# Transposing the V strip on the vector engine, straight from its PSUM bank, instead of through an SBUF copy and tensor-engine transposes

A Trainium2 kernel in raw Bass, reviewed for correctness before it was run.

## The reference

~~~python
import jax, jax.numpy as jnp
from jax import lax
import numpy as np
D_MODEL = 2048
BATCH = 1
SEQ = 128
DEPTH = 2
DEC_BATCH = 1
DEC_SEQ = 256
PAST_LEN = 128
GRID_W = 64
EXPAND = 2
E_MIX = EXPAND * D_MODEL
E_A = E_MIX // 2
E_B = E_MIX - E_A
HEAD_DIM = 128
N_HEADS_A = E_A // HEAD_DIM
NA_ROWS = 8
NA_COLS = 16
NA_QB = 16
NA_KS = NA_QB + NA_COLS
SHORT_CONV = 3
E_C = E_MIX
CONF_CONV = 31
N_EVEN = (DEPTH + 1) // 2
N_ODD = DEPTH // 2
ALPHA = (2.0 * DEPTH) ** 0.25
BETA = (8.0 * DEPTH) ** -0.25
LN_EPS = 1e-5
NEG_BIG = -1e30
kernel_name = "hybrid_natten_shortconv_conformer_dit_step"
def layernorm(x, g, b):
    xf = x.astype(jnp.float32)
    mu = jnp.mean(xf, axis=-1, keepdims=True)
    var = jnp.mean(jnp.square(xf - mu), axis=-1, keepdims=True)
    y = (xf - mu) * lax.rsqrt(var + LN_EPS)
    return (y * g.astype(jnp.float32) + b.astype(jnp.float32)).astype(x.dtype)
def dwconv(x, w):
    k = w.shape[0]
    return lax.conv_general_dilated(
        x, w[:, None, :].astype(x.dtype), window_strides=(1,),
        padding=[(k // 2, k // 2)], dimension_numbers=("NWC", "WIO", "NWC"),
        feature_group_count=x.shape[-1])
def adaln(cond, w_ada, b_ada):
    m = jax.nn.silu(cond) @ w_ada + b_ada
    shift, scale, gate = jnp.split(m, 3, axis=-1)
    return shift, scale, gate
def even_projections(h, w_in):
    return jnp.split(h @ w_in, 8, axis=-1)
def heads(t):
    b, s, _ = t.shape
    return t.reshape(b, s, N_HEADS_A, HEAD_DIM)
def short_conv_branch(bg, cg, xin, gb, conv_w):
    return jax.nn.silu(gb) * bg * dwconv(cg * xin, conv_w)
def context_attention(q, k, v):
    s = jnp.einsum("bqhd,bkhd->bhqk", q, k).astype(jnp.float32) * (HEAD_DIM ** -0.5)
    p = jax.nn.softmax(s, axis=-1).astype(v.dtype)
    o = jnp.einsum("bhqk,bkhd->bqhd", p, v)
    return o.reshape(q.shape[0], q.shape[1], E_A)
def neighbourhood_attention(q, k, v, k_ctx, v_ctx, rpb):
    bsz, t = q.shape[0], q.shape[1]
    rows = t // GRID_W
    kh = min(NA_ROWS, rows)
    ncb = GRID_W // NA_QB
    qg = q.reshape(bsz, rows, ncb, NA_QB, N_HEADS_A, HEAD_DIM)
    kg = k.reshape(bsz, rows, GRID_W, N_HEADS_A, HEAD_DIM)
    vg = v.reshape(bsz, rows, GRID_W, N_HEADS_A, HEAD_DIM)
    r = jnp.arange(rows)
    start_r = jnp.clip(r - kh // 2, 0, rows - kh)
    row_idx = start_r[:, None] + jnp.arange(kh)[None, :]
    c0 = jnp.arange(ncb) * NA_QB
    s_col = jnp.clip(c0 - NA_COLS // 2, 0, GRID_W - NA_KS)
    col_idx = s_col[:, None] + jnp.arange(NA_KS)[None, :]
    kw = kg[:, row_idx[:, :, None, None], col_idx[None, None, :, :]]
    vw = vg[:, row_idx[:, :, None, None], col_idx[None, None, :, :]]
    q_col = c0[:, None] + jnp.arange(NA_QB)[None, :]
    start_c = jnp.clip(q_col - NA_COLS // 2, 0, GRID_W - NA_COLS)
    kc = col_idx[:, None, :]
    valid = (kc >= start_c[:, :, None]) & (kc < start_c[:, :, None] + NA_COLS)
    dr_i = (row_idx - r[:, None]) + (NA_ROWS - 1)
    dc_i = jnp.clip(kc - q_col[:, :, None] + (NA_COLS - 1), 0, 2 * NA_COLS - 2)
    bias = rpb[:, dr_i[:, None, None, :, None], dc_i[None, :, :, None, :]]
    scale = HEAD_DIM ** -0.5
    s_win = jnp.einsum("brnqhd,brinjhd->bhrnqij", qg, kw).astype(jnp.float32) * scale
    s_win = s_win + bias.astype(jnp.float32)[None]
    s_win = jnp.where(valid[:, :, None, :], s_win, NEG_BIG)
    nwin = kh * NA_KS
    s_win = s_win.reshape(s_win.shape[:5] + (nwin,))
    s_ctx = jnp.einsum("brnqhd,blhd->bhrnql", qg, k_ctx).astype(jnp.float32) * scale
    p = jax.nn.softmax(jnp.concatenate([s_win, s_ctx], axis=-1), axis=-1).astype(v.dtype)
    p_win = p[..., :nwin].reshape(p.shape[:5] + (kh, NA_KS))
    p_ctx = p[..., nwin:]
    o = (jnp.einsum("bhrnqij,brinjhd->brnqhd", p_win, vw)
         + jnp.einsum("bhrnql,blhd->brnqhd", p_ctx, v_ctx))
    return o.reshape(bsz, t, E_A)
def even_context(h, w_in, conv_w, w_out):
    q, k, v, ga, bg, cg, xin, gb = even_projections(h, w_in)
    q, k, v = heads(q), heads(k), heads(v)
    o_a = context_attention(q, k, v) * jax.nn.silu(ga)
    o_b = short_conv_branch(bg, cg, xin, gb, conv_w)
    out = jnp.concatenate([o_a, o_b], axis=-1) @ w_out
    return out, k, v
def even_latent(h, k_ctx, v_ctx, w_in, conv_w, rpb, w_out):
    q, k, v, ga, bg, cg, xin, gb = even_projections(h, w_in)
    o_a = neighbourhood_attention(heads(q), heads(k), heads(v), k_ctx, v_ctx, rpb) * jax.nn.silu(ga)
    o_b = short_conv_branch(bg, cg, xin, gb, conv_w)
    return jnp.concatenate([o_a, o_b], axis=-1) @ w_out
def odd_mixer(h, w_in, conv_w, conv_b, ln_g, ln_b, w_out):
    a, b, g = jnp.split(h @ w_in, 3, axis=-1)
    u = a * jax.nn.sigmoid(b)
    u = dwconv(u, conv_w) + conv_b
    u = jax.nn.silu(layernorm(u, ln_g, ln_b))
    return (u * jax.nn.silu(g)) @ w_out
def setup_inputs(seed: int = 0) -> dict:
    key = jax.random.key(seed)
    ks = jax.random.split(key, 24)
    f32 = jnp.float32
    nrm = lambda k, s: jax.random.normal(k, s, f32)
    return {
        "x_prompt": nrm(ks[0], (BATCH, SEQ, D_MODEL)),
        "x_sample": nrm(ks[1], (DEC_BATCH, DEC_SEQ, D_MODEL)),
        "cache_k": nrm(ks[2], (DEC_BATCH, N_EVEN, PAST_LEN, N_HEADS_A, HEAD_DIM)),
        "cache_v": nrm(ks[3], (DEC_BATCH, N_EVEN, PAST_LEN, N_HEADS_A, HEAD_DIM)),
        "c": nrm(ks[4], (DEC_BATCH, D_MODEL)),
        "c_ctx": nrm(ks[5], (D_MODEL,)),
        "w_ada": nrm(ks[6], (DEPTH, D_MODEL, 3 * D_MODEL)) * D_MODEL ** -0.5,
        "b_ada": nrm(ks[7], (DEPTH, 3 * D_MODEL)) * 0.01,
        "ln_g": 1.0 + 0.01 * nrm(ks[8], (DEPTH, D_MODEL)),
        "ln_b": 0.01 * nrm(ks[9], (DEPTH, D_MODEL)),
        "w_in_even": nrm(ks[10], (N_EVEN, D_MODEL, 4 * E_A + 4 * E_B)) * D_MODEL ** -0.5,
        "conv_short_w": nrm(ks[11], (N_EVEN, SHORT_CONV, E_B)) * SHORT_CONV ** -0.5,
        "rpb": 0.02 * nrm(ks[12], (N_EVEN, N_HEADS_A, 2 * NA_ROWS - 1, 2 * NA_COLS - 1)),
        "w_out_even": nrm(ks[13], (N_EVEN, E_MIX, D_MODEL)) * (E_MIX ** -0.5) * BETA,
        "w_in_odd": nrm(ks[14], (N_ODD, D_MODEL, 3 * E_C)) * D_MODEL ** -0.5,
        "conv_conf_w": nrm(ks[15], (N_ODD, CONF_CONV, E_C)) * CONF_CONV ** -0.5,
        "conv_conf_b": 0.01 * nrm(ks[16], (N_ODD, E_C)),
        "ln_conf_g": 1.0 + 0.01 * nrm(ks[17], (N_ODD, E_C)),
        "ln_conf_b": 0.01 * nrm(ks[18], (N_ODD, E_C)),
        "w_out_odd": nrm(ks[19], (N_ODD, E_C, D_MODEL)) * (E_C ** -0.5) * BETA,
    }
def reference(x_prompt, x_sample, cache_k, cache_v, c, c_ctx, w_ada, b_ada, ln_g, ln_b,
              w_in_even, conv_short_w, rpb, w_out_even, w_in_odd, conv_conf_w, conv_conf_b,
              ln_conf_g, ln_conf_b, w_out_odd):
    y_p = x_prompt
    y_s = x_sample
    ks_new, vs_new = [], []
    for l in range(DEPTH):
        sh_c, sc_c, gt_c = adaln(c_ctx, w_ada[l], b_ada[l])
        sh_s, sc_s, gt_s = adaln(c, w_ada[l], b_ada[l])
        sh_s, sc_s, gt_s = sh_s[:, None, :], sc_s[:, None, :], gt_s[:, None, :]
        h_p = y_p * (1.0 + sc_c) + sh_c
        h_s = y_s * (1.0 + sc_s) + sh_s
        if l % 2 == 0:
            e = l // 2
            o_p, k_p, v_p = even_context(h_p, w_in_even[e], conv_short_w[e], w_out_even[e])
            o_s = even_latent(h_s, cache_k[:, e], cache_v[:, e], w_in_even[e], conv_short_w[e],
                              rpb[e], w_out_even[e])
            ks_new.append(k_p)
            vs_new.append(v_p)
        else:
            o = l // 2
            o_p = odd_mixer(h_p, w_in_odd[o], conv_conf_w[o], conv_conf_b[o], ln_conf_g[o],
                            ln_conf_b[o], w_out_odd[o])
            o_s = odd_mixer(h_s, w_in_odd[o], conv_conf_w[o], conv_conf_b[o], ln_conf_g[o],
                            ln_conf_b[o], w_out_odd[o])
        y_p = layernorm(ALPHA * y_p + gt_c * o_p, ln_g[l], ln_b[l])
        y_s = layernorm(ALPHA * y_s + gt_s * o_s, ln_g[l], ln_b[l])
    new_k = jnp.stack(ks_new, axis=1)
    new_v = jnp.stack(vs_new, axis=1)
    return (y_p, y_s, new_k, new_v)
_drawn_inputs = setup_inputs
def setup_inputs(seed=0):
    import zlib
    import numpy as np
    out = dict(_drawn_inputs(seed))
    spreads = {}
    factors = {'cache_k': 4.48,
     'cache_v': 4.059,
     'b_ada': 5.251,
     'ln_g': 12.908,
     'ln_b': 12.911,
     'rpb': 200.0,
     'conv_conf_b': 23.292,
     'ln_conf_g': 200.0,
     'ln_conf_b': 200.0}
    for name, (base, spread) in spreads.items():
        noise = np.random.default_rng([zlib.crc32(name.encode()), seed]).standard_normal(out[name].shape)
        drawn = base * np.exp(spread * noise) if base else spread * noise
        out[name] = __import__('jax').numpy.asarray(drawn.astype(out[name].dtype))
    for name, factor in factors.items():
        out[name] = (out[name] * factor).astype(out[name].dtype)
    return out
~~~

## The kernel before

This version passed the check below.

Parts that the change does not touch are left out, as marked.

~~~python
from contextlib import ExitStack
import concourse.bass as bass
from concourse import mybir
ALU = mybir.AluOpType
ACT = mybir.ActivationFunctionType
AX_X = mybir.AxisListType.X
F32 = mybir.dt.float32
F32R = mybir.dt.float32r
ds = bass.ds
P = 128
D = 2048
KD = D // P
TC, TL = 128, 256
T = TC + TL
E_MIX = 4096
KE = E_MIX // P
HEADS = 16
GRID_W = 64
ROWS = TL // GRID_W
NA_ROWS, NA_COLS = 8, 16
N_DR = 2 * ROWS - 1
SKEW_W = 2 * GRID_W
RPB_R, RPB_C = 2 * NA_ROWS - 1, 2 * NA_COLS - 1
SCALE = float(P) ** -0.5
TAPS = 31
HALO = TAPS // 2
ALPHA = 4.0 ** 0.25
LN_EPS = 1e-5
SLAB_K = 8
RING = 4
SCRATCH = 22 * 1024 + 512
PARAMS = {}
# ... lines 33 to 37 left out
N_PARAMS = _at
class Phase:
# ... lines 40 to 61 left out
    def a(self, i, k):
        return self.a0 + k + i * self.na
    def used(self, i, s):
        return self.w(i, self.weights.index((s, self.parts - 1))) + 1 + RING
    def bank(self, i, s):
# ... lines 67 to 75 left out
CHUNK = 4 * P
PARTS = 8
GROUPS = KD // 4
MAPS = [(j, a, q) for j in range(GROUPS) for a in range(2) for q in range(PARTS)]
MAP_RING = 10
PAIRS = [[(0, 0), (1, 0)], [(2, 0), (3, 0)], [(0, 1), (1, 1)], [(2, 1), (3, 1)]]
PAIRS += [[(4, 0), (4, 1)], [(5, 0), (5, 1)], [(6, 0), (7, 0)], [(6, 1), (7, 1)]]
BESIDE = [0, 2, 2, 2, 2, 0, 0, 0]
# ... lines 84 to 89 left out
AHEAD = 6
FIRST_PAIRS = [[(0, 0), (1, 0)], [(2, 0), (3, 0)], [(4, 0), (5, 0)], [(0, 1), (1, 1)], [(2, 1), (3, 1)], [(4, 1), (5, 1)]]
FIRST_PAIRS += PAIRS[6:]
FIRST = Phase(None, 1, [("w", s, q) for pair in FIRST_PAIRS for s, q in pair])
FIRST_SLOTS = list(range(AHEAD)) * 2 + list(range(RING))
EVEN = Phase(FIRST, HEADS, _order, first=1)
TOP_FREE = EVEN.w(HEADS - 1, 2 * 7 - 1) + 1 + RING
LOAD_WITH_MAPS = {15: (0, 1), 17: (2,), 19: (3,), 23: (4,), 25: (5,), 41: (6,), 43: (7,), 45: (8,), 49: (9,), 55: (10,),
                  59: (11,)}
X_WITH_MAPS = {11 + 16 * j: j for j in range(GROUPS)}
RAW_IN_START = 12
OUT_SLABS = [("w", s, q) for q in range(4) for s in range(4)]
LATE_CHUNK = HEADS - 1
# ... lines 103 to 106 left out
WITH_GATE = (1, 2, 4, 5, 7)
# ... lines 108 to 113 left out
RAMP = [(k, t) for t in range(6) for k in range(3)] + [(0, 6), (0, 7)] + [(k, t) for t in (6, 7) for k in (1, 2)]
# ... lines 115 to 121 left out
ODD_TAIL = len(_order)
# ... lines 123 to 126 left out
ODD = Phase(OUT0, 1, _order)
ODD_STRIP = {name: s for s, name in enumerate(ODD_STRIPS)}
ODD_LAST = [ODD.weights.index((s, 1)) for s in range(ODD.nstrips)]
PAIRS_ODD = ODD.nw // 2
NORM_FROM = ODD_TAIL // 2 + 5
NORM = {NORM_FROM + n: range(4 * n, 4 * n + 4) for n in range(KE // 4)}
SPLIT = {PAIRS_ODD - 2 + n: range(4 * n, 4 * n + 4) for n in range(KE // 4)}
# ... lines 134 to 136 left out
EVEN_SECTIONS = [2, 1, 0, 3, 5, 6, 4, 7]
V_, K_, Q_, GA_, CG_, XIN_, BG_, GB_ = range(8)
ADDED = {}
# ... lines 140 to 142 left out
POOLED = KD - 1
CALLS = (POOLED, KE - 2, POOLED)
BEFORE = (0, KD, KD + KE)
CLEARED = (1, 2 + POOLED, 3 + POOLED + KE - 2)
CENTERED_BY_DVE = (0, 2, 4, 6, 8, 10)
CENTERED_BY_POOL = tuple(t for t in range(KD) if t not in CENTERED_BY_DVE)
CENTERED_EARLY = (0, 2)
AFFINE_BY_DVE = (6, 11, 15)
AFFINE_BY_ACT = tuple(t for t in range(KD) if t not in AFFINE_BY_DVE)
# ... lines 152 to 164 left out
def program(nc, xT, w_ada, w_in_even, w_out_even, w_in_odd, w_out_odd, params, conf_w, rpb,
            cache_k, cache_v, mask, ident, yT, new_k, new_v):
    ctx = ExitStack()
    with ctx:
        sb = lambda name, shape, dt=F32: nc.alloc_sbuf_tensor(name, [P] + shape, dt)
        sem = lambda name: ctx.enter_context(nc.semaphore(name))
# ... lines 171 to 196 left out
        mod_next = sb("mod_next", [2, KD, 2])
        eyes = sb("eye", [P + 2])
        eye, pick = eyes[:, 0:P], eyes[:, P:P + 2]
        ones = sb("ones", [P])
        at, _ = arena("blocks", 4 * T * 4)
# ... lines 202 to 210 left out
        rstd = placed("rstd", [T], F32, at + T * 4)
        square = [placed(f"square{e}", [T], F32, at + (2 + e) * T * 4) for e in range(2)]
        mean_col, square_col, var_col, rstd_col = (rstd[:, 4 * n:4 * n + 3] for n in range(4))
        part = placed("part", [2, CHUNK], F32, at)
        at, _ = arena("mixer_scratch", SCRATCH)
        base = at
        def scratch(name, shape):
            nonlocal at
            n = 4
            for k in shape:
                n *= k
            t = placed(name, shape, F32, at)
            at += -(-n // 32) * 32
            assert at <= base + SCRATCH
            return t
        vT, kT, qT = (scratch(n, [T]) for n in ("vT", "kT", "qT"))
        vk = scratch("vk", [3, P])
        kcT = scratch("kcT", [P])
        cv = scratch("cv", [P])
        prob = scratch("prob", [7 * P])
        probT = scratch("probT", [7, P])
        bias = scratch("bias", [2, TL])
        msk = scratch("msk", [2, TL])
        cx = scratch("cx", [T + 3])
        sgb = scratch("sgb", [T])
        stat = scratch("stat", [4, 3])
        at = base
        cw = scratch("cw", [KE, TAPS])
        PADW = T + 3 * HALO
        up = [scratch(f"up{e}", [PADW]) for e in range(2)]
        sig = [scratch(f"sig{e}", [T]) for e in range(2)]
        sg = [scratch(f"sg{e}", [T]) for e in range(2)]
        part_late = placed("part_late", [2, CHUNK], F32, at)
        lg = [scratch(f"lg{e}", [T]) for e in range(4)]
        at = base
        rows = scratch("rows", [2, CHUNK])
        bank = [nc.alloc_psum_tensor(f"bank{b}", [P, 512], F32) for b in range(8)]
        STRIP = bank[0:4]
        B_V, B_S0, B_S1, B_MISC = 4, 5, 6, 7
        acc = [bank[b][:, 0:PADW - 2 * HALO] for b in (B_V, B_MISC)]
        mean_bank, rstd_bank = bank[B_V][:, 0:T], bank[B_MISC][:, 0:T]
        made = [bank[b][:, 0:T] for b in (B_V, B_MISC, 3)]
        skew = nc.dram_tensor("skew", (HEADS, N_DR, GRID_W, SKEW_W), F32, kind="Internal").ap()
        gates = nc.dram_tensor("gates", (KE, P, T), F32, kind="Internal").ap()
        window = skew.rearrange("h r q c -> h r (q c)")[:, :, GRID_W - 1:GRID_W - 1 + GRID_W * (SKEW_W - 1)]\
            .rearrange("h r (q c) -> h q r c", q=GRID_W)[:, :, :, 0:GRID_W]
        def slot_of(ph, k):
            return FIRST_SLOTS[k] if ph is FIRST and k < FIRST.nw else ph.w(0, k) % RING
        def strip_of(ph, s):
            return bank[{CG_: B_V, XIN_: B_MISC}[s]] if ph is FIRST and s in (CG_, XIN_) else STRIP[s % RING]
        def par_of(name):
            a, b = PARAMS[name]
# ... lines 263 to 268 left out
        lo_ready = [sem("lo_ready_even"), sem("lo_ready_odd")]
        slab_used = sem("slab_used")
        ada_used = sem("ada_used")
        bank_free = [sem(f"bank_free{s}") for s in range(RING)]
        x_landed = [sem(f"x_landed{j}") for j in range(GROUPS)]
        eye_landed, params_landed = sem("eye_landed"), sem("params_landed")
        cond_cleared = sem("cond_cleared")
        conf_w_landed = sem("conf_w_landed")
        cond_ready = sem("cond_ready")
        rows_out, turned, mod_ready = sem("rows_out"), sem("turned"), sem("mod_ready")
        gates_stored, gates_landed = [sem(f"gates_stored{e}") for e in range(2)], [sem(f"gates_landed{e}") for e in range(4)]
        consts_ready = sem("consts_ready")
        dve_step = sem("dve_step")
        full_ready, top_ready = sem("full_ready"), sem("top_ready")
        h_ready = sem("h_ready")
        part_turned, part_summed = sem("part_turned"), sem("part_summed")
        att_T, att_S, att_PT, att_O = (sem(n) for n in ("att_T", "att_S", "att_PT", "att_O"))
        vk_ready, max_ready, exp_ready, recip_ready, p_ready, pt_ready = (
            sem(n) for n in ("vk_ready", "max_ready", "exp_ready", "recip_ready", "p_ready", "pt_ready"))
        head_done = sem("head_done")
        skewed, bias_landed, cache_landed, bias_ready = (
            sem(n) for n in ("skewed", "bias_landed", "cache_landed", "bias_ready"))
        affine_done = sem("affine_done")
        kv_stored, kt_free, y_stored = sem("kv_stored"), sem("kt_free"), sem("y_stored")
        osplit_top, osplit_ready = sem("osplit_top"), sem("osplit_ready")
        z_added, z_ready, x_scaled, total_ready = (sem(n) for n in ("z_added", "z_ready", "x_scaled", "total_ready"))
        pool_centered = sem("pool_centered")
        mean_done, centered, squared, square_used, scaled, x_ready = (
            sem(n) for n in ("mean_done", "centered", "squared", "square_used", "scaled", "x_ready"))
        u_ready, pivot_ready, pivot_applied, energy_ready = (
            sem(n) for n in ("u_ready", "pivot_ready", "pivot_applied", "energy_ready"))
        mean_taken, mean_known, context_ready = sem("mean_taken"), sem("mean_known"), sem("context_ready")
# ... lines 301 to 303 left out
        un_ready, us_ready, mixed_ready = (sem(n) for n in ("un_ready", "us_ready", "mixed_ready"))
        def evicted(eng, ph, i, s):
            b, value = ph.bank(i, s)
            eng.wait_ge(bank_free[b], value + 1)
        def low_half(eng, ph, i, k):
            slot, _ = ph.raw(i, "w", k)
# ... lines 310 to 315 left out
        def _(sp):
            sp.dma_start(par[:], params).then_inc(params_landed, 16)
            sp.dma_start(eyes[:], ident).then_inc(eye_landed, 16)
            for e in range(2):
                sp.sem_inc(lo_ready[e], RING // 2)
            sp.sem_inc(ada_used, RING)
            def load(ph, i, r, src):
                slot = (ph.raw0 + r) % RING
# ... lines 324 to 327 left out
                else:
                    sp.wait_ge(ada_used, ph.a(i, k) + 1 + RING)
                sp.sem_inc(slots_found, 1)
                sp.dma_start(raw_flat[slot][:, 0:src.shape[1]], src).then_inc(raw_landed[slot], 16)
            def slab_of(ph, r, slabs, strip):
# ... lines 333 to 347 left out
            for n in range(len(MAPS)):
# ... lines 349 to 352 left out
                for r in LOAD_WITH_MAPS.get(n, ()):
                    load_even(0, r, FIRST)
            for r in range(RAW_IN_START, FIRST.nraw):
                load_even(0, r, FIRST)
            with sp.Fori(1, EVEN.bodies) as i:
                for r in range(EVEN.nraw):
# ... lines 359 to 382 left out
        def _(pe):
# ... lines 384 to 386 left out
            def slab(ph, i, k, hi, lo, blocks_ready=None, t0=0, t1=SLAB_K):
                s, q = ph.weights[k]
                b, value = ph.bank(i, s)
                out = (strip_of(ph, s) if ph is FIRST else STRIP[b])[:, 0:T]
                slot = slot_of(ph, k)
                odd, ready = ph.low(i, k)
                if t0 == 0:
                    if q == 0 and not (ph is FIRST and s in (CG_, XIN_)):
                        pe.wait_ge(bank_free[b], value)
                    pe.wait_ge(lo_ready[odd], ready)
                for t in range(t0, t1):
# ... lines 398 to 404 left out
                if t1 == SLAB_K:
                    mm.then_inc(slab_used, 1)
            def map_slots(j, a, q):
                if q == 0 and (j or a):
# ... lines 409 to 427 left out
            def ahead(k, t0, t1):
                slab(FIRST, 0, k, h_hi, h_lo, (h_ready, 0), t0, t1)
            for j in range(GROUPS):
                for a in range(2):
# ... lines 432 to 445 left out
            pe.wait_ge(h_ready, KD)
            pe.sem_inc(head_done, 1)
            def turn_partials(i):
                pe.wait_ge(ada_used, EVEN.a(i, PARTS - 1) + 1 + RING)
                for n in range(8):
                    ins = pe.transpose(bank[B_S0 + n // 4][:, n % 4 * P:(n % 4 + 1) * P],
                                       part[:, n % 2, n // 2 * P:(n // 2 + 1) * P], eye)
                ins.then_inc(part_turned, 1)
            def turn_late():
                pe.wait_ge(ada_used, OUT0.a(OUT0.bodies - 1, 3) + 1 + RING)
                for n in range(8):
                    ins = pe.transpose(bank[(B_V, B_MISC)[n // 4]][:, n % 4 * P:(n % 4 + 1) * P],
                                       part_late[:, n % 2, n // 2 * P:(n // 2 + 1) * P], eye)
                ins.then_inc(part_turned, 1)
            def even_head(i, first):
                def strip(s):
                    k = EVEN.weights.index((s, 0))
                    slab(EVEN, i, k, h_hi, h_lo)
                    slab(EVEN, i, k + 1, h_hi, h_lo)
                if first:
                    slab(FIRST, 0, 2 * BG_, h_hi, h_lo, None, 0, SLAB_K // 2)
                    evicted(pe, FIRST, 0, CG_)
                else:
                    for k in range(8):
                        slab(EVEN, i, k, h_hi, h_lo)
                    strip(CG_)
                evicted(pe, EVEN, i, V_)
                evicted(pe, EVEN, i, K_)
                pe.wait_ge(head_done, i + 1)
                for j in range(3):
                    ins = pe.transpose(bank[B_V][:, j * P:(j + 1) * P], vT[:, j * P:(j + 1) * P], eye)
                ins.then_inc(att_T, 1)
                if first:
                    slab(FIRST, 0, 2 * BG_, h_hi, h_lo, None, SLAB_K // 2, SLAB_K)
                    evicted(pe, FIRST, 0, XIN_)
                else:
                    slab(EVEN, i, 2 * XIN_, h_hi, h_lo)
                    turn_partials(i)
                    slab(EVEN, i, 2 * XIN_ + 1, h_hi, h_lo)
                evicted(pe, EVEN, i, Q_)
                pe.wait_ge(cache_landed, 32 * i + 32)
                if not first:
                    pe.wait_ge(part_summed, 2 * i)
                for qt, b in ((0, B_S0), (1, B_S1)):
                    q_tile = qT[:, TC + qt * P:TC + (qt + 1) * P]
                    pe.matmul(bank[b][:, 0:TL], q_tile, kT[:, TC:T], start=True, stop=True)
                    pe.matmul(bank[b][:, TL:TL + P], q_tile, kcT[:], start=True, stop=True)
                pe.matmul(bank[B_MISC][:, 0:P], qT[:, 0:TC], kT[:, 0:TC], start=True, stop=True).then_inc(att_S, 1)
                for k in range(2 * BG_ + first, 2 * BG_ + 3):
                    slab(EVEN, i, k, h_hi, h_lo)
                pe.wait_ge(p_ready, i + 1)
                for j in range(3):
                    for qt in range(2):
                        n = 2 * j + qt
                        pe.transpose(bank[B_S0 + n // 4][:, n % 4 * P:(n % 4 + 1) * P],
                                     prob[:, qt * 3 * P + j * P:qt * 3 * P + (j + 1) * P], eye)
                pe.transpose(bank[B_S1][:, 2 * P:3 * P], prob[:, 6 * P:7 * P], eye).then_inc(att_PT, 1)
                slab(EVEN, i, 2 * BG_ + 3, h_hi, h_lo)
                pe.wait_ge(pt_ready, 2 * i + 2)
                pe.wait_ge(vk_ready, i + 1)
                pe.matmul(bank[B_V][:, 0:TC], vk[:, 0, :], probT[:, 6, :], start=True, stop=True)
                for j, v in enumerate((vk[:, 1, :], vk[:, 2, :], cv[:])):
                    mm = pe.matmul(bank[B_V][:, TC:T], v, probT[:, 2 * j:2 * j + 2, :].rearrange("p a b -> p (a b)"),
                                   start=(j == 0), stop=(j == 2))
                mm.then_inc(att_O, 1)
            even_head(0, True)
            with pe.Fori(1, EVEN.bodies) as i:
# ... lines 513 to 530 left out
            def spread(b, column):
                for n in range(T // P):
                    ins = pe.transpose(bank[b][:, n * P:(n + 1) * P], column[:, n:n + 1].to_broadcast([P, P]), eye)
                return ins
            def token_moments(call, src, count):
# ... lines 536 to 566 left out
            HIGH_FIRST = 3
            for t in range(HIGH_FIRST):
                pe.wait_ge(top_ready, KD + t + 1)
                for k in range(3):
                    if not t:
                        odd, ready = ODD.low(0, k)
                        pe.wait_ge(bank_free[ODD.bank(0, k)[0]], ODD.bank(0, k)[1])
                        pe.wait_ge(lo_ready[odd], ready)
                    slot, out = ODD.w(0, k) % RING, STRIP[ODD.bank(0, k)[0]][:, 0:T]
                    pe.matmul(out, w_hi[slot][:, t, :], h_hi[:, t, :], start=(t == 0), stop=False)
                    pe.matmul(out, w_lo[slot][:, t, :], h_hi[:, t, :], start=False, stop=False)
                pe.wait_ge(h_ready, KD + t + 1)
                for k in range(3):
                    slot, out = ODD.w(0, k) % RING, STRIP[ODD.bank(0, k)[0]][:, 0:T]
                    pe.matmul(out, w_hi[slot][:, t, :], h_lo[:, t, :], start=False, stop=False)
            for k, t in RAMP[3 * HIGH_FIRST:]:
# ... lines 583 to 593 left out
        def _(act):
            act.sem_inc(slab_used, RING)
            def split_high(ph, i, pair):
                for k in (2 * pair, 2 * pair + 1):
                    high_half(ph, i, k)
            def high_half(ph, i, k):
                slot, turn = ph.raw(i, "w", k)
                mine = slot_of(ph, k)
                act.wait_ge(raw_landed[slot], 16 * (turn + 1))
                if ph is not FIRST or k >= FIRST.nw:
                    act.wait_ge(slab_used, ph.w(i, k) + 1)
                elif k >= AHEAD:
                    act.wait_ge(slab_used, RING + k - AHEAD + 1)
                act.activation(w_hi[mine][:], raw[slot][:], ACT.Copy).then_inc(hi_ready, 1)
            act.wait_ge(params_landed, 16)
            act.wait_ge(cond_cleared, 1)
            act.activation(cond[:, :, 0:2], par_of("cond").rearrange("p (t c) -> p t c", c=2),
                           ACT.Silu).then_inc(cond_ready, 1)
            for t in range(KD):
                act.wait_ge(full_ready, t + 1)
                act.activation(h_hi[:, t, :], full[t % 2][:], ACT.Copy).then_inc(top_ready, 1)
                for k in {3: range(0, 6), 7: range(6, 9), 11: range(9, 12)}.get(t, ()):
                    high_half(FIRST, 0, k)
            def last_gate(i):
                act.wait_ge(slab_used, EVEN.used(i, GB_))
                act.activation(sgb[:], STRIP[GB_ % RING][:, 0:T], ACT.Silu).then_inc(bank_free[GB_ % RING], 1)
            def even_head(i, first):
                ph = FIRST if first else EVEN
                def strip_out(s, to, func):
                    act.wait_ge(slab_used, ph.used(i, s))
                    act.activation(to, strip_of(ph, s)[:, 0:T], func).then_inc(bank_free[s % RING], 1)
                if first:
                    high_half(FIRST, 0, 12)
                else:
                    last_gate(i - 1)
                    split_high(EVEN, i, 1)
                    split_high(EVEN, i, 2)
                    split_high(EVEN, i, 3)
                strip_out(V_, vT[:], ACT.Copy)
                if first:
                    high_half(FIRST, 0, 13)
                act.wait_ge(kt_free, i + 1)
                strip_out(K_, kT[:], ACT.Copy)
                if not first:
                    split_high(EVEN, i, 4)
                strip_out(Q_, qT[:], ACT.Copy)
                strip_out(GA_, o[:, ds(i, 1), :], ACT.Silu)
                if not first:
                    split_high(EVEN, i, 5)
                strip_out(CG_, o[:, ds(i + HEADS, 1), :], ACT.Copy)
                if first:
                    split_high(FIRST, 0, 7)
                act.wait_ge(att_T, i + 1)
                act.wait_ge(kt_free, i + 1)
                act.activation(vk[:].rearrange("p a b -> p (a b)"), bank[B_V][:, 0:3 * P], ACT.Copy).then_inc(vk_ready, 1)
                if not first:
                    split_high(EVEN, i, 6)
                    split_high(EVEN, i, 7)
                act.wait_ge(max_ready, i + 1)
                for n, (a, b) in enumerate(((0, 3), (3, 6), (6, 7))):
                    p = prob[:, a * P:b * P]
                    act.activation(p, p, ACT.Exp, bias=stat[:, 0, n:n + 1],
                                   accum_out=stat[:, 1, n:n + 1]).then_inc(exp_ready, 1)
                act.wait_ge(recip_ready, i + 1)
                for n, (a, b) in enumerate(((0, 3), (3, 6), (6, 7))):
                    p = prob[:, a * P:b * P]
                    ins = act.activation(p, p, ACT.Copy, scale=stat[:, 3, n:n + 1])
                ins.then_inc(p_ready, 1)
                split_high(FIRST if first else EVEN, i, 8)
                act.wait_ge(att_PT, i + 1)
                act.activation(probT[:, 0:4, :].rearrange("p a b -> p (a b)"), bank[B_S0][:], ACT.Copy)\
                   .then_inc(pt_ready, 1)
                act.activation(probT[:, 4:7, :], bank[B_S1][:, 0:3 * P].rearrange("p (a b) -> p a b", a=3),
                               ACT.Copy).then_inc(pt_ready, 1)
            even_head(0, True)
            with act.Fori(1, EVEN.bodies) as i:
                even_head(i, False)
            act.wait_ge(slab_used, TOP_FREE)
            act.wait_ge(head_done, HEADS // 2 + 1)
            for k in range(4):
                act.activation(o_hi[:, k, :], o[:, k, :], ACT.Copy).then_inc(osplit_top, 1)
            last_gate(HEADS - 1)
            for k in range(4, SLAB_K):
                act.activation(o_hi[:, k, :], o[:, k, :], ACT.Copy).then_inc(osplit_top, 1)
            def out_projection(ph, layer):
                def advance(n):
                    k = n - 2
                    if SLAB_K <= k < KE:
                        if k == SLAB_K:
                            act.wait_ge(head_done, HEADS + 1)
                            act.wait_ge(slab_used, ph.w0 + RING)
                        act.activation(o_hi[:, k, :], o[:, k, :], ACT.Copy).then_inc(osplit_top, 1)
                def body(i, first, last):
                    for pair in range(8):
# ... lines 688 to 719 left out
            for t in range(KD):
# ... lines 721 to 723 left out
                act.wait_ge(full_ready, KD + t + 1)
                act.activation(h_hi[:, t, :], made[t % 3], ACT.Copy).then_inc(top_ready, 1)
                if t in (10, 11):
                    high_half(ODD, 0, t - 6)
            for e in range(2):
                act.sem_inc(gates_stored[e], 16)
            def gate_out(s, c):
                act.wait_ge(slab_used, ODD.used(0, s))
                act.wait_ge(gates_stored[c % 2], 16 * (c // 2 + 1))
                b, _ = ODD.bank(0, s)
                act.activation(sg[c % 2][:], STRIP[b][:, 0:T], ACT.Silu).then_inc(bank_free[b], 1)
                evicted(act, ODD, 0, s)
                act.dma_start(gates[c], sg[c % 2][:]).then_inc(gates_stored[c % 2], 16)
            def sigmoid_out(s, c):
                act.wait_ge(slab_used, ODD.used(0, s))
                if c >= 2:
                    evicted(act, ODD, 0, ODD_STRIP["a", c - 2])
                b, _ = ODD.bank(0, s)
                act.activation(sig[c % 2][:], STRIP[b][:, 0:T], ACT.Sigmoid).then_inc(bank_free[b], 1)
            def gate_in(k):
                if k >= 4:
# ... lines 745 to 747 left out
            def odd_step(n):
                for k in SPLIT.get(n, ()):
                    act.wait_ge(mixed_ready, k + 1)
                    if k == 0:
                        act.wait_ge(slab_used, ODD.w(0, ODD.nw - 5) + 1 + RING)
                    if k == KD // 2:
                        act.wait_ge(slab_used, OUT1.w0 + RING)
                    act.activation(o_hi[:, k, :], o[:, k, :], ACT.Copy).then_inc(osplit_top, 1)
                for k in NORM.get(n, ()):
                    g, b = (par_of(name)[:, k:k + 1] for name in ("conf_g", "conf_lb"))
# ... lines 758 to 793 left out
        def _(dve):
# ... lines 795 to 855 left out
            def even_head(i, first):
# ... lines 857 to 859 left out
                def map_ahead():
# ... lines 861 to 874 left out
                    dve.wait_ge(ada_used, EVEN.a(i, k) + 1 + RING)
                def strip_ahead(n):
                    for h in range(2):
                        low_half(dve, FIRST if first else EVEN, i, 2 * n + 2 + h)
                        if not first and BESIDE[n] > h:
                            map_ahead()
                if first:
                    for j in range(GROUPS):
                        row_out(j, 0)
                        for k in {1: (4, 5), 2: (6, 7), 3: (10, 11)}.get(j, ()):
                            low_half(dve, FIRST, 0, k)
                        row_out(j, 1)
                        finish(j)
                        for k in {0: (0, 1, 2, 3), 2: (8, 9)}.get(j, ()):
                            low_half(dve, FIRST, 0, k)
                    low_half(dve, FIRST, 0, 12)
                    low_half(dve, FIRST, 0, 13)
                else:
                    for n in range(5):
                        strip_ahead(n)
                    strip_ahead(XIN_)
                if not first:
                    sum_partials(i)
                mix = o[:, ds(i + HEADS, 1), :].rearrange("p a b -> p (a b)")
                xin = strip_of(FIRST if first else EVEN, XIN_)
                dve.wait_ge(slab_used, (FIRST if first else EVEN).used(i, XIN_))
                evicted(dve, EVEN, i, CG_)
                dve.tensor_tensor(cx[:, 1:1 + TC], xin[:, 0:TC], mix[:, 0:TC], ALU.mult)
                ins = dve.tensor_tensor(cx[:, 2 + TC:2 + T], xin[:, TC:T], mix[:, TC:T], ALU.mult)
                ins.then_inc(bank_free[XIN_ % RING], 1)
                evicted(dve, EVEN, i, XIN_)
                strip_ahead(BG_)
                for tap in range(3):
                    wt = par_of("short_w")[:, ds(i + tap * KD, 1)]
# ... lines 909 to 914 left out
                    step(ins)
                dve.wait_ge(att_S, i + 1)
                dve.wait_ge(bias_ready, i + 1)
                for qt, b in ((0, B_S0), (1, B_S1)):
                    at0 = qt * 3 * P
                    dve.scalar_tensor_tensor(prob[:, at0:at0 + TL], bank[b][:, 0:TL], SCALE, bias[:, qt, :],
                                             ALU.mult, ALU.add)
                    dve.tensor_scalar(prob[:, at0 + TL:at0 + 3 * P], bank[b][:, TL:3 * P], SCALE, None, ALU.mult)
                step(dve.tensor_scalar(prob[:, 6 * P:7 * P], bank[B_MISC][:, 0:P], SCALE, None, ALU.mult))
                dve.tensor_reduce(stat[:, 2, 0:2], prob[:, 0:6 * P].rearrange("p (a b) -> p a b", a=2), AX_X, ALU.max)
                step(dve.tensor_reduce(stat[:, 2, 2:3], prob[:, 6 * P:7 * P], AX_X, ALU.max))
                dve.tensor_scalar(stat[:, 0, :], stat[:, 2, :], -1.0, None, ALU.mult).then_inc(max_ready, 1)
                dve.wait_ge(exp_ready, 3 * i + 3)
                dve.reciprocal(stat[:, 3, :], stat[:, 1, :]).then_inc(recip_ready, 1)
                dve.wait_ge(slab_used, EVEN.used(i, BG_))
                ins = dve.tensor_tensor(mix, mix, STRIP[BG_ % RING][:, 0:T], ALU.mult)
                ins.then_inc(bank_free[BG_ % RING], 1)
                evicted(dve, EVEN, i, BG_)
                strip_ahead(GB_)
            def head_out(i):
                mix = o[:, ds(i + HEADS, 1), :].rearrange("p a b -> p (a b)")
                evicted(dve, EVEN, i, GB_)
                step(dve.tensor_tensor(mix, mix, sgb[:], ALU.mult))
                head = o[:, ds(i, 1), :].rearrange("p a b -> p (a b)")
                dve.wait_ge(att_O, i + 1)
                evicted(dve, EVEN, i, GA_)
                dve.tensor_tensor(head, head, bank[B_V][:, 0:T], ALU.mult).then_inc(head_done, 1)
            def sum_partials(i):
                dve.wait_ge(part_turned, i)
                for h, b in enumerate((B_S0, B_S1)):
                    dve.tensor_reduce(mod_flat[:, ds((i - 1) * 8 + 4 * KD + 4 * h, 4)],
                                      bank[b][:, 0:4 * P].rearrange("p (a b) -> p a b", a=4), AX_X, ALU.add)\
                       .then_inc(part_summed, 1)
            even_head(0, True)
            with dve.Fori(1, EVEN.bodies) as i:
# ... lines 950 to 973 left out
            def out_projection(ph, layer):
# ... lines 975 to 978 left out
                def body(i, first, last):
                    for pair in range(8):
# ... lines 981 to 1011 left out
                        for s in {6: (0, 1), 7: (2, 3)}.get(pair, ()):
                            t = 4 * i + s
                            dve.wait_ge(slab_used, ph.used(i, s))
                            dve.wait_ge(x_scaled, KD * layer + t + 1)
                            for c, (a, b) in reversed(tuple(enumerate(((0, TC), (TC, T))))):
                                g = mod[:, 3 * layer + 2, t, c:c + 1]
                                ins = dve.scalar_tensor_tensor(x[:, t, a:b], STRIP[s][:, a:b], g, x[:, t, a:b],
                                                               ALU.mult, ALU.add)
                            if i == 0:
# ... lines 1021 to 1158 left out
            def product(c):
                s = ODD_STRIP["a", c]
                dve.wait_ge(slab_used, ODD.used(0, s))
                evicted(dve, ODD, 0, s + 1)
                b, _ = ODD.bank(0, s)
                u = up[c % 2]
                dve.tensor_tensor(u[:, HALO:HALO + TC], STRIP[b][:, 0:TC], sig[c % 2][:, 0:TC], ALU.mult)
                dve.tensor_tensor(u[:, 2 * HALO + TC:2 * HALO + T], STRIP[b][:, TC:T], sig[c % 2][:, TC:T], ALU.mult)\
                   .then_inc(bank_free[b], 1)
                evicted(dve, ODD, 0, s)
            product(0)
            for c in range(KE):
# ... lines 1171 to 1191 left out
        def _(pool):
            pool.memset(cond[:], 0.0).then_inc(cond_cleared, 1)
            pool.sem_inc(kt_free, 1)
            def skew_of(first, last, dr0, dr1):
                at = first * RPB_R * RPB_C + (dr0 + NA_ROWS - ROWS) * RPB_C + NA_COLS - GRID_W
# ... lines 1197 to 1204 left out
            def cache_of(i):
                pool.dma_start(kcT[:], cache_k[ds(i, 1)].rearrange("a d t -> (a d) t")).then_inc(cache_landed, 16)
                pool.dma_start(cv[:], cv_v[:, ds(i * P, P)]).then_inc(cache_landed, 16)
            def bias_of(i):
                for r in range(ROWS):
                    rows = slice(r % 2 * GRID_W, (r % 2 + 1) * GRID_W)
                    band = window[ds(i, 1), :, ROWS - 1 - r:2 * ROWS - 1 - r, :].rearrange("a q r c -> (a q) r c")
                    pool.dma_start(bias[rows, r // 2, :].rearrange("p (k c) -> p k c", k=ROWS), band)\
                        .then_inc(bias_landed, 16)
                pool.wait_ge(bias_landed, 16 * (ROWS + 1) + i * (16 * ROWS))
                pool.tensor_tensor(bias[:], bias[:], msk[:], ALU.add).then_inc(bias_ready, 1)
            def context_out(i):
                pool.wait_ge(skewed, 16)
                pool.wait_ge(vk_ready, i + 1)
                pool.dma_start(nv_v[:, ds(i * P, P)], vk[:, 0, :]).then_inc(kv_stored, 16)
                pool.dma_start(new_k[ds(i, 1)].rearrange("a d t -> (a d) t"), kT[:, 0:TC]).then_inc(kv_stored, 16)
                pool.wait_ge(kv_stored, 32 * i + 32)
                pool.sem_inc(kt_free, 1)
            cache_of(0)
            pool.wait_ge(skewed, 16)
            bias_of(0)
            pool.wait_ge(h_ready, KD)
            for dr in range(N_DR):
                pool.wait_ge(slab_used, 6 + dr + 1 + RING)
                skew_of(1, HEADS, dr, dr + 1)
            context_out(0)
            with pool.Fori(1, HEADS) as i:
                pool.wait_ge(skewed, 16 * (1 + N_DR))
                pool.wait_ge(head_done, i + 1)
                cache_of(i)
                bias_of(i)
                context_out(i)
            def add_with_square(call, t, src, ready, count):
# ... lines 1238 to 1243 left out
                pool.wait_ge(energy_ready, CLEARED[call] + t + 1)
                pool.sem_inc(square_used, 1)
            def clear_sums(call, width):
                if call:
# ... lines 1248 to 1306 left out
STEPS_OF = {-1: range(0, 8), 0: range(8, 12), 1: range(12, 16), 2: range(16, 20), 3: range(20, 24),
            4: range(24, 29), 5: range(29, KE + 3)}
EVEN_STEPS = 6 + PARTS * 3
_pairs = [(j, a, q) for j in range(GROUPS) for a in range(2) for q in range(0, PARTS, 2)]
UNITS = [(k, t) for q, t0 in ((0, 0), (0, 4), (1, 0)) for k in range(AHEAD * q, AHEAD * q + AHEAD) for t in range(t0, t0 + 4)]
WITH_MAPS = {pair: UNITS[3 * n:3 * n + 3] for n, pair in enumerate(_pairs[10:])}
UNITS_LEFT = UNITS[3 * len(WITH_MAPS):]
_INS = ["xT", "w_ada", "w_in_even", "w_out_even", "w_in_odd", "w_out_odd", "params", "conf_w", "rpb",
        "cache_k", "cache_v", "mask", "ident"]
_OUTS = [("yT", (P, KD, T)), ("new_k", (HEADS, P, TC)), ("new_v", (1, 1, TC, HEADS, P))]
def kernel(**inputs):
# ... lines 1318 to 1345 left out
    a["mask"] = np.tile(outside, (2, 2 * ROWS)).reshape(P, 2, TL)
    nc = bacc.Bacc("TRN2", target_bir_lowering=False, num_devices=1)
    arrays, args = {}, []
    for name in _INS:
        v = np.ascontiguousarray(a[name])
        arrays[f"in_{name}_dram"] = v
        args.append(nc.dram_tensor(f"in_{name}_dram", v.shape, mybir.dt.from_np(v.dtype), kind="ExternalInput").ap())
    for name, shape in _OUTS:
        args.append(nc.dram_tensor(f"out_{name}_dram", shape, F32, kind="ExternalOutput").ap())
# ... lines 1355 to 1359 left out
~~~

## The change

Each attention head needs V with tokens on partitions. Until now ScalarE copied the V strip to `vT`, TensorE transposed it in three blocks into `B_V`, and ScalarE copied that into `vk`. The new `turn_values` lets VectorE read the strip in its PSUM bank and write `vk` directly, as sixteen instructions of 32×32 blocks. This drops `vT`, the semaphore `att_T`, two ScalarE copies and three TensorE transposes per head, and the new_k store gets its own wait on the K eviction.

~~~diff
--- before.py
+++ after.py
@@ -222,9 +222,9 @@
             t = placed(name, shape, F32, at)
             at += -(-n // 32) * 32
             assert at <= base + SCRATCH
             return t
-        vT, kT, qT = (scratch(n, [T]) for n in ("vT", "kT", "qT"))
+        kT, qT = (scratch(n, [T]) for n in ("kT", "qT"))
         vk = scratch("vk", [3, P])
         kcT = scratch("kcT", [P])
         cv = scratch("cv", [P])
         prob = scratch("prob", [7 * P])
@@ -281,9 +281,9 @@
         dve_step = sem("dve_step")
         full_ready, top_ready = sem("full_ready"), sem("top_ready")
         h_ready = sem("h_ready")
         part_turned, part_summed = sem("part_turned"), sem("part_summed")
-        att_T, att_S, att_PT, att_O = (sem(n) for n in ("att_T", "att_S", "att_PT", "att_O"))
+        att_S, att_PT, att_O = (sem(n) for n in ("att_S", "att_PT", "att_O"))
         vk_ready, max_ready, exp_ready, recip_ready, p_ready, pt_ready = (
             sem(n) for n in ("vk_ready", "max_ready", "exp_ready", "recip_ready", "p_ready", "pt_ready"))
         head_done = sem("head_done")
         skewed, bias_landed, cache_landed, bias_ready = (
@@ -468,14 +468,10 @@
                 else:
                     for k in range(8):
                         slab(EVEN, i, k, h_hi, h_lo)
                     strip(CG_)
-                evicted(pe, EVEN, i, V_)
                 evicted(pe, EVEN, i, K_)
                 pe.wait_ge(head_done, i + 1)
-                for j in range(3):
-                    ins = pe.transpose(bank[B_V][:, j * P:(j + 1) * P], vT[:, j * P:(j + 1) * P], eye)
-                ins.then_inc(att_T, 1)
                 if first:
                     slab(FIRST, 0, 2 * BG_, h_hi, h_lo, None, SLAB_K // 2, SLAB_K)
                     evicted(pe, FIRST, 0, XIN_)
                 else:
@@ -628,9 +624,8 @@
                     last_gate(i - 1)
                     split_high(EVEN, i, 1)
                     split_high(EVEN, i, 2)
                     split_high(EVEN, i, 3)
-                strip_out(V_, vT[:], ACT.Copy)
                 if first:
                     high_half(FIRST, 0, 13)
                 act.wait_ge(kt_free, i + 1)
                 strip_out(K_, kT[:], ACT.Copy)
@@ -642,11 +637,8 @@
                     split_high(EVEN, i, 5)
                 strip_out(CG_, o[:, ds(i + HEADS, 1), :], ACT.Copy)
                 if first:
                     split_high(FIRST, 0, 7)
-                act.wait_ge(att_T, i + 1)
-                act.wait_ge(kt_free, i + 1)
-                act.activation(vk[:].rearrange("p a b -> p (a b)"), bank[B_V][:, 0:3 * P], ACT.Copy).then_inc(vk_ready, 1)
                 if not first:
                     split_high(EVEN, i, 6)
                     split_high(EVEN, i, 7)
                 act.wait_ge(max_ready, i + 1)
@@ -887,11 +879,15 @@
                         finish(j)
                         for k in {0: (0, 1, 2, 3), 2: (8, 9)}.get(j, ()):
                             low_half(dve, FIRST, 0, k)
                     low_half(dve, FIRST, 0, 12)
+                    turn_values(i, FIRST)
                     low_half(dve, FIRST, 0, 13)
                 else:
-                    for n in range(5):
+                    for n in range(3):
+                        strip_ahead(n)
+                    turn_values(i, EVEN)
+                    for n in range(3, 5):
                         strip_ahead(n)
                     strip_ahead(XIN_)
                 if not first:
                     sum_partials(i)
@@ -930,8 +926,18 @@
                 ins = dve.tensor_tensor(mix, mix, STRIP[BG_ % RING][:, 0:T], ALU.mult)
                 ins.then_inc(bank_free[BG_ % RING], 1)
                 evicted(dve, EVEN, i, BG_)
                 strip_ahead(GB_)
+            def turn_values(i, ph):
+                dve.wait_ge(slab_used, ph.used(i, V_))
+                dve.wait_ge(kt_free, i + 1)
+                values = STRIP[V_ % RING][:, 0:T].rearrange("p (a b) -> p a b", b=P)
+                for c in range(0, P, 32):
+                    for t in range(0, P, 32):
+                        ins = dve.transpose(vk[t:t + 32, :, c:c + 32], values[c:c + 32, :, t:t + 32])
+                ins.then_inc(vk_ready, 1)
+                dve.wait_ge(vk_ready, i + 1)
+                dve.sem_inc(bank_free[V_ % RING], 1)
             def head_out(i):
                 mix = o[:, ds(i + HEADS, 1), :].rearrange("p a b -> p (a b)")
                 evicted(dve, EVEN, i, GB_)
                 step(dve.tensor_tensor(mix, mix, sgb[:], ALU.mult))
@@ -1216,8 +1222,9 @@
             def context_out(i):
                 pool.wait_ge(skewed, 16)
                 pool.wait_ge(vk_ready, i + 1)
                 pool.dma_start(nv_v[:, ds(i * P, P)], vk[:, 0, :]).then_inc(kv_stored, 16)
+                evicted(pool, EVEN, i, K_)
                 pool.dma_start(new_k[ds(i, 1)].rearrange("a d t -> (a d) t"), kT[:, 0:TC]).then_inc(kv_stored, 16)
                 pool.wait_ge(kv_stored, 32 * i + 32)
                 pool.sem_inc(kt_free, 1)
             cache_of(0)
~~~

## The check

The check is the build for the chip, then a run in the instruction-level simulator with its race detector on. The run must end, and the outputs must be finite and agree with the reference within bounds. The ways it can end:

A. it passes
B. a data race: two accesses to the same memory (SBUF, PSUM or DRAM) that nothing orders, a PSUM bank conflict among them
C. a semaphore race: a wait that different increments can meet, or an increment or clear that is not ordered with a wait and can change what the wait sees
D. deadlock or hang: instructions wait on each other for ever, whether the build finds the cycle, the simulator stops, or the run times out
E. NaN or inf turns up in an output or on the way
F. wrong values: finite, but they differ from the reference by more than the check allows
G. a read of memory that was never written or still holds another tile's data, or an access out of bounds
H. the build refuses the kernel: no space, an operand or instruction that the hardware rules do not allow, or a check of the builder such as low-precision accumulation
I. the chip stops the program with an error

## The review, before the run

**Block arithmetic.** `values[c:c + 32, :, t:t + 32]` and `vk[t:t + 32, :, c:c + 32]` are both [32, 3, 32]. The Trainium skill's VectorE page says this transpose works on independent 32×32 blocks. Flattened, the three runs of 32 are exactly blocks j = 0..2, so `vk[t+f, j, c+p] = values[c+p, j, t+f]`, the layout the old path gave. Sixteen (c, t) pairs cover all 128×128. All start partitions are multiples of 32, there is one input, and the output is fp32 in SBUF. Whether the builder takes a 3-D fp32 PSUM source cannot be read here.

**Writing `vk`.**
- PE reads of head i-1 (att_O) precede head i's V slabs in PE order. `dve.wait_ge(slab_used, ph.used(i, V_))` therefore covers them without `att_T`.
- The new_v store of head i-1 is covered by `dve.wait_ge(kt_free, i + 1)`, because Pool increments `kt_free` only after `kv_stored`.
- PE and Pool both wait `vk_ready >= i + 1`. Only the last transpose increments it, which is enough on an in-order engine; the two `cx` products already rely on the same pattern.

**Bank 0.**
- DVE waits for its own `vk_ready` before `sem_inc(bank_free[V_ % RING], 1)`, so its PSUM reads are over. There is still one V increment per head.
- For i ≥ 1, PE's CG slab (q == 0) waits for that increment.
- In head 0, CG sits in `B_V`, so DVE's V increment and ACT's CG increment are unordered. `evicted(pe, FIRST, 0, CG_)` and `evicted(dve, EVEN, i, CG_)` should need the count 2, hence both. The one visible wait for count 1, `evicted(pe, EVEN, i, V_)`, is removed.

**Bank `B_V`.** The next writer is now att_O. In head 0 PE still waits for CG's eviction first, and later heads keep `head_done >= i + 1`.

**`kT` to new_k.** `vk_ready` no longer implies ACT's K copy. `evicted(pool, EVEN, i, K_)` replaces it. The XIN increment on the same semaphore comes after CG's eviction, which ACT does after K, so it cannot stand in for K.

**Deadlock.**
- Head 0: `turn_values` needs slab 6, so `slab_used` ≥ 11. ACT's `high_half` 12 already required 11. `low_half` 12 is issued before the wait, and `kt_free` starts at 1.
- Heads i ≥ 1: the V strip ends at k = 4. `strip_ahead(0..2)` has produced low halves through k = 7. PE first needs V evicted at k = 8. ACT's order does not wait on DVE here.
- `kt_free` depends on Pool's previous head, which waits only on earlier work.

**Moved addresses.** Removing `vT` shifts scratch by 1536 bytes.
- `kT` is at 0, `qT` at 1536, `vk` at 3072–4608, `kcT` at 4608.
- `rows` (0–4096) now overlaps `vk`. PE's reads of `rows` precede h tile 15 and thus slab 6, which DVE waits for.
- The early `cache_of(0)` DMA into `kcT` stays clear of `rows`.
- `lg` now reaches `sgb`, but ACT has passed `head_done >= HEADS + 1` by then. `part_late` reaches `cx`; its writer appears to be DVE, the engine that uses `cx`.
- `cw` (0–3968) now overlaps `vk`. Its load is not shown. It already had to wait for `kT`'s last store and the last score matmuls; a wait on the last `head_done` would also cover att_O.

**Initialisation and numerics.** Matmuls write all T columns of bank 0, and a transpose moves fp32 unchanged.

**Least trusted places.** These are the builder's rules for the 3-D PSUM transpose, and the unseen wait before the `cw` load. The shared `bank_free[0]` in head 0 comes next.

Chances: A 71%, B 8%, C 5%, D 2%, E 1%, F 4%, G 1%, H 7%, I 1%.

Forecast: A

## The result

The version passed the check.

## An earlier try

An earlier version of this change failed with a data race:

~~~text
RaceCondition: Single-core race (core 0)
READ(kT_77) without proper synchronization with prior op WRITE(kT_77) which is Activation instruction #55, but this READ is only synchronized with Activation instructions through #54. The current op is SDMA packets on SWDGE queue 0 (qPoolDynamic) engines 0,1,2,3,4,5,6,7,8,9,10,11,12,13,14,15 (#24 on engine 0).
Prior Instruction I-11212 : ACT Activation wait:S[slab_used]>=R[Activation_tmp_11209] out=[dt.float32@kT_77_set:[[384, 128], [1, 384]]] in=[dt.float32@bank1_set:[[512, 128], [1, 384]], 0, 1, 0] func=ActivationFunctionType.Copy  update:S[bank_free1]++1
Current Instruction I-17039 :  PL DMACopy out=[dt.float32@out_new_k_dram_set:R[Pool_tmp_17000][[128, 128], [1, 128]], R64[Pool_bcreg1_lo:Pool_bcreg1_hi]] in=[dt.float32@kT_77_set:[[384, 128], [1, 128]], R64[Pool_bcreg1_lo:Pool_bcreg1_hi]] queue=qPoolDynamic mode=Copy oob_is_err=True cce_op=AluOpType.bypass single_packet=False ant_dge_precooked=False  update:S[kv_stored]+=16
~~~

From that version to this one:

~~~diff
--- before.py
+++ after.py
@@ -1217,18 +1217,19 @@
                     band = window[ds(i, 1), :, ROWS - 1 - r:2 * ROWS - 1 - r, :].rearrange("a q r c -> (a q) r c")
                     pool.dma_start(bias[rows, r // 2, :].rearrange("p (k c) -> p k c", k=ROWS), band)\
                         .then_inc(bias_landed, 16)
                 pool.wait_ge(bias_landed, 16 * (ROWS + 1) + i * (16 * ROWS))
                 pool.tensor_tensor(bias[:], bias[:], msk[:], ALU.add).then_inc(bias_ready, 1)
             def context_out(i):
                 pool.wait_ge(skewed, 16)
                 pool.wait_ge(vk_ready, i + 1)
                 pool.dma_start(nv_v[:, ds(i * P, P)], vk[:, 0, :]).then_inc(kv_stored, 16)
+                evicted(pool, EVEN, i, K_)
                 pool.dma_start(new_k[ds(i, 1)].rearrange("a d t -> (a d) t"), kT[:, 0:TC]).then_inc(kv_stored, 16)
                 pool.wait_ge(kv_stored, 32 * i + 32)
                 pool.sem_inc(kt_free, 1)
             cache_of(0)
             pool.wait_ge(skewed, 16)
             bias_of(0)
             pool.wait_ge(h_ready, KD)
             for dr in range(N_DR):
                 pool.wait_ge(slab_used, 6 + dr + 1 + RING)
~~~

## Which parts matter

Each of these was run through the same check:

- the change without its part at lines 285 to 285 (from `att_T, att_S, att_PT, att_O = (sem(n) for n in ("att_T", "att_S", "att`) of the kernel before: passed the check

## Why

**K copy to the new_k store.** This place is decided by a run. In the kernel before, ACT copied K into `kT`, then later copied `bank[B_V]` into `vk` and incremented `vk_ready`. Pool's `pool.wait_ge(vk_ready, i + 1)` therefore also covered the `kT` write, because both came from one in-order engine.

Once `turn_values` moved the increment to DVE, it no longer covered ACT's K copy. The earlier try lacked a replacement, and the detector stopped at a read of `kT_77` against the ACT copy from `bank1`, the instruction whose update is `S[bank_free1]++1`. That increment is what `evicted(pool, EVEN, i, K_)` waits for. The line is the whole difference between that version and this one.

On the natural reading of the counts, the wait cannot be met by the wrong increment. K and XIN share `bank_free[1]`, but DVE releases XIN only after `evicted(dve, EVEN, i, CG_)`, and ACT evicts CG after K. It also closes no cycle. ACT's K copy in head i needs `kt_free` at i + 1, which Pool supplied at the end of the previous head (or at the start, for head 0), before it waits here.

**Reuse of `vk`.** PE reads `vk` in the att_O matmuls of one head before it issues the next head's V slabs, so `dve.wait_ge(slab_used, ph.used(i, V_))` orders the overwrite. The new_v DMA is ordered by `dve.wait_ge(kt_free, i + 1)`: one initial increment, plus one per finished `context_out`. Without that DVE wait, nothing shown would hold the transposes back from a store still reading `vk` (not run).

**Release of bank 0.** DVE performs `dve.wait_ge(vk_ready, i + 1)` before `dve.sem_inc(bank_free[V_ % RING], 1)`. The last transpose carries the `vk_ready` increment, so the bank is released only when the reads are complete. The Trainium skill's page "PSUM — Partial Sum Buffer" says a sequencer instruction waits only for earlier ones to be dispatched. Dropping the DVE wait would let `sem_inc(bank_free[V_ % RING], 1)` release the bank while it is still being read (not run).

**Two producers on `bank_free[0]` in head 0.** `strip_of` puts CG in `B_V` there, yet its eviction still increments `bank_free[0]`. V's increment now comes from DVE and CG's from ACT, with no visible order between them. No visible wait depends on which comes first: on the natural reading of the counts, the CG waits need both. The removed `evicted(pe, EVEN, i, V_)` asked for one increment alone, but in head 0 PE reached it after `evicted(pe, FIRST, 0, CG_)`, which on that reading had already seen both.

**Layout and values.** The sixteen calls give `vk[t+f, j, c+p] = values[c+p, j, t+f]`, which is what the three TensorE transposes gave. The build accepted the fp32 [32, 3, 32] operands with a PSUM source, and the outputs agreed. Swapping `c` and `t` on one side only would have misplaced the blocks (not run).

**Moved addresses.** Removing `vT` slides `scratch` by 1536 bytes, so `rows` and `cw` now overlap `vk`. The run raised no race there. The wait before the `cw` load is in lines left out, so which line provides that order is not shown.

**The removed semaphore.** Keeping the old line that declares `att_T` also passed, so that deletion is only tidying. Apart from the earlier try, which lacked the Pool wait on K, no run tests the other parts of the change separately.

## On a chip

The pass does not show that the chip runs `dve.transpose` on fp32 blocks read from PSUM as the simulator does. The Trainium skill's page "VectorE: DVE Perf Modes" describes 32×32 blocks and times a bf16 case that writes SBUF, so nothing shown settles this form on a chip. Nor does any run shown say whether sixteen small VectorE instructions are faster than the path they replace.

## The review in hindsight

The forecast was right. The deciding step was "`vk_ready` no longer implies ACT's K copy. `evicted(pool, EVEN, i, K_)` replaces it." The earlier try confirms it exactly: without that one line the detector reported a race on `kT`. The review also checked that XIN's increment on the same semaphore could not stand in for K's.

Its count of `bank_free[0]` in head 0, where two engines now increment one semaphore, was another useful step, though no run tests it. It noticed that the only visible wait for a count of 1 had been removed.

The doubts it ranked highest were about the builder's rules for a 3-D PSUM transpose and the unseen order before the `cw` load. Both rested on things that the printed code cannot settle, and the review said so. No real flaw stands out.

## What to carry to other kernels

When a semaphore's increment moves from one engine to another, list every waiter and ask what else the old increment proved by program order on the old engine. Here it also proved that `kT` was written, and the version without a separate wait for that raced. When an instruction only signals from the sequencer, as `sem_inc` does, and is to show that datapath work is complete, put a wait that covers that work, or an explicit drain, before it. Where two engines come to increment one semaphore, check that every wait needs all of the increments or an order between them.
